# A change to a kernel

A Trainium2 kernel in Tile. Each change is traced through the code before it is run; then its result is given, and at the end why.

## The inputs

From the reference program:

~~~python
D_MODEL = 1024
BATCH = 1
SEQ = 128
DEPTH = 1
DEC_BATCH = 1
DEC_SEQ = 1024
PAST_LEN = 128
GRID_W = 64
GLA_HEADS = 4
GLA_DK = D_MODEL // 16
GLA_DV = D_MODEL // 8
GLA_LOWRANK = 16
GLA_GATE_NORM = 16.0
HGRN_HEADS = 4
HGRN_EXPAND = D_MODEL // 8
HGRN_DV = D_MODEL // 8
GLA_KW = GLA_HEADS * GLA_DK
GLA_VW = GLA_HEADS * GLA_DV
HGRN_KW = HGRN_HEADS * HGRN_EXPAND
HGRN_VW = HGRN_HEADS * HGRN_DV
IN_SIZES = (GLA_KW, GLA_KW, GLA_VW, GLA_VW, 2 * GLA_LOWRANK, HGRN_KW, 2 * HGRN_KW, HGRN_VW, HGRN_VW)
IN_WIDTH = GLA_KW * 2 + GLA_VW * 2 + 2 * GLA_LOWRANK + HGRN_KW * 3 + HGRN_VW * 2
FFN_HIDDEN = ((8 * D_MODEL // 3 + 127) // 128) * 128
CONV_W = 3
CHUNK = 16
EPS = 1e-6
kernel_name = 'hybrid_gla_hgrn2_diffusion_step'
_drawn_inputs = setup_inputs
def setup_inputs(seed: int = 0) -> dict:
    key = jax.random.key(seed)
    ks = jax.random.split(key, 24)
    n = lambda i, shape: jax.random.normal(ks[i], shape, jnp.float32)
    return {
        'x_prompt': n(0, (BATCH, SEQ, D_MODEL)),
        'x_sample': n(1, (DEC_BATCH, DEC_SEQ, D_MODEL)),
        'state_gla': 0.5 * n(2, (DEC_BATCH, DEPTH, 2, GLA_HEADS, GLA_DK, GLA_DV)),
        'state_hgrn': 0.5 * n(3, (DEC_BATCH, DEPTH, 2, HGRN_HEADS, HGRN_EXPAND, HGRN_DV)),
        'c': n(4, (DEC_BATCH, D_MODEL)),
        'c_ctx': n(5, (D_MODEL,)),
        'w_ada': 0.5 * D_MODEL ** -0.5 * n(6, (DEPTH, D_MODEL, 6 * D_MODEL)),
        'b_ada': 0.02 * n(7, (DEPTH, 6 * D_MODEL)),
        'norm1': 1.0 + 0.02 * n(8, (DEPTH, D_MODEL)),
        'norm2': 1.0 + 0.02 * n(9, (DEPTH, D_MODEL)),
        'w_in': D_MODEL ** -0.5 * n(10, (DEPTH, D_MODEL, IN_WIDTH)),
        'w_gla_up': GLA_LOWRANK ** -0.5 * n(11, (DEPTH, 2, GLA_LOWRANK, GLA_KW)),
        'b_gla': 0.1 * n(12, (DEPTH, 2, GLA_KW)),
        'hgrn_lb': 0.5 * n(13, (DEPTH + 1, 2, HGRN_KW)),
        'gla_norm': 1.0 + 0.02 * n(14, (DEPTH, GLA_DV)),
        'hgrn_norm': 1.0 + 0.02 * n(15, (DEPTH, HGRN_DV)),
        'w_out': D_MODEL ** -0.5 * n(16, (DEPTH, D_MODEL, D_MODEL)),
        'w_ffn_up': D_MODEL ** -0.5 * n(17, (DEPTH, D_MODEL, 2 * FFN_HIDDEN)),
        'ffn_conv': (CONV_W * CONV_W) ** -0.5 * n(18, (DEPTH, CONV_W, CONV_W, 2 * FFN_HIDDEN)),
        'b_ffn_conv': 0.02 * n(19, (DEPTH, 2 * FFN_HIDDEN)),
        'w_ffn_down': FFN_HIDDEN ** -0.5 * n(20, (DEPTH, FFN_HIDDEN, D_MODEL)),
        'final_norm': 1.0 + 0.02 * n(21, (D_MODEL,)),
    }
def setup_inputs(seed=0):
    import zlib
    import numpy as np
    out = dict(_drawn_inputs(seed))
    spreads = {}
    factors = {'state_gla': 8.0,
     'state_hgrn': 7.513,
     'norm2': 8.0,
     'gla_norm': 8.0,
     'hgrn_norm': 8.0,
     'b_ffn_conv': 8.0,
     'final_norm': 2.749}
    for name, (base, spread) in spreads.items():
        noise = np.random.default_rng([zlib.crc32(name.encode()), seed]).standard_normal(out[name].shape)
        drawn = base * np.exp(spread * noise) if base else spread * noise
        out[name] = __import__('jax').numpy.asarray(drawn.astype(out[name].dtype))
    for name, factor in factors.items():
        out[name] = (out[name] * factor).astype(out[name].dtype)
    return out
~~~

## The kernel

This version passes the check below. Parts that the changes do not touch are left out, as marked.

~~~python
from contextlib import ExitStack, nullcontext
from itertools import chain
import concourse.bass as bass
import concourse.tile as tile
from concourse import mybir
from concourse._compat import with_exitstack
F32 = mybir.dt.float32
F32R = mybir.dt.float32r
BF16 = mybir.dt.bfloat16
U8 = mybir.dt.uint8
AF = mybir.ActivationFunctionType
ALU = mybir.AluOpType
PSUM = bass.MemoryType.PSUM
DRAM = bass.MemoryType.DRAM
P = 128
D = 1024
NS = 1024
NT = 1152
NTILE = 9
KT = 8
BL = 384
NHID = 22
NPAIR = 11
HID = 2816
GRID = 64
# ... lines 26 to 30 left out
def aps(t, off, dims, p0=0, p1=P):
    b = t[p0:p1, off : off + 1]
    return bass.AP(b.tensor, b.offset, [list(b.ap[0])] + [list(d) for d in dims])
def flat(t):
    n = len(t.shape)
    if n == 2:
        return t
    names = " ".join("abcdef"[: n - 1])
    return t.rearrange(f"p {names} -> p ({names})")
@with_exitstack
def kernel_body(ctx: ExitStack, tc: tile.TileContext, ins, outs, stop=None):
    nc = tc.nc
    y_prompt, y_sample, new_gla, new_hgrn = outs
    def pool(stack, name, bufs, space=None, side=None):
# ... lines 45 to 49 left out
    anchor = {}
    def after(key):
        return tc.issue_after(anchor[key].ins) if key in anchor else nullcontext()
    def split_lo(eng, out, full, hi):
        return eng.tensor_tensor(out, full, hi.bitcast(F32), op=ALU.subtract)
# ... lines 55 to 57 left out
    rawp = pool(es_w, "raw", 2)
    wpa = {"h": pool(es_w, "wh", 3), "l": pool(es_w, "wl", 3)}
    dram = pool(ctx, "dram", 1, DRAM)
    masks = mixc.tile([P, 7, P], U8, name="masks")
    low_masks = mixc.tile([P, NLOW, LB], U8, name="low_masks")
    ident = const.tile([P, P], F32, name="ident")
    mhalf = const.tile([P, 1], F32, name="mhalf")
    nc.gpsimd.memset(mhalf, -0.5)
    one_c = const.tile([P, 1], F32, name="one_c")
    nc.gpsimd.memset(one_c, 1.0)
    scr_merged = [[dram.tile([P, 2, 2, BL], F32, name=f"scr_m{p}_{b}") for b in range(3)] for p in range(4)]
    scr_wo = [dram.tile([P, 2, D], F32, name=f"scr_wo{f}") for f in range(8)]
    scr_x1 = [dram.tile([P, D], F32, name=f"scr_x1_{t}") for t in range(NTILE)]
    scr_pre = [dram.tile([P, D], F32, name=f"scr_pre_{t}") for t in range(6)]
    scr_lr = [dram.tile([P, BL], F32, name=f"scr_lr{b}") for b in range(3)]
# ... lines 73 to 79 stand in the diff
    slots = {"w": [wpa], "raw": [rawp], "n": 0, "fixed": None, "raws": []}
    def turn(key):
        slots["n"] += 1
        return slots[key][slots["n"] // 2 % len(slots[key])]
    def next_raw():
        slots["raws"].append(slots["raws"].pop(0))
        return slots["raws"][-1]
    def load_w(srcs, shape, eng):
        if slots["fixed"]:
            raw = next_raw()
            hi, lo = slots["fixed"].pop(0)
            slots["fixed"].append((hi, lo))
        else:
            wp = turn("w")
            raw = turn("raw").tile([P] + shape, F32, name="raw", tag="raw")
            hi = wp["h"].tile([P] + shape, F32R, name="wh", tag="wh")
            lo = wp["l"].tile([P] + shape, F32R, name="wl", tag="wl")
        if isinstance(srcs, (list, tuple)):
            n = shape[-1] // len(srcs)
            for i, src in enumerate(srcs):
                anchor["load"] = nc.sync.dma_start(raw[..., i * n : (i + 1) * n], src)
        else:
            anchor["load"] = nc.sync.dma_start(raw, srcs)
        nc.scalar.activation(hi, raw, AF.Copy)
        split_lo(eng, lo, raw, hi)
        return hi, lo
# ... lines 106 to 108 left out
    def reload_w_out(f):
        slots["n"] += 1
        wp = turn("w")
        hi = wp["h"].tile([P, D], F32R, name="wh", tag="wh")
        lo = wp["l"].tile([P, D], F32R, name="wl", tag="wl")
        for i, t in enumerate((hi, lo)):
            nc.sync.dma_start(t.bitcast(F32), scr_wo[f][:, i, :])
        return hi, lo
    def w_cols(wap, c, eng):
        return load_w(wap[:, c : c + P].rearrange("(k p) c -> p k c", p=P), [KT, P], eng)
    def w_rows(wap, r, eng):
        return load_w(wap[r * P : (r + 1) * P, :], [D], eng)
    def w_wide(wap, cs, eng):
        n = 2 * P // len(cs)
        return [
            load_w(
                [wap[i * 512 : (i + 1) * 512, c : c + n].rearrange("(k p) c -> p k c", p=P) for c in cs],
                [4, 2 * P],
                eng,
# ... lines 128 to 173 left out
    lo_t, hi_t, lo_f, hi_f = slice(0, 512), slice(512, NS), slice(0, 512), slice(512, D)
    def row(c, fs):
        return w_down[c * P : (c + 1) * P, fs]
    PRODUCTS = {
        1: lambda j: (scr_g[2 * j][:, lo_t], row(2 * j, lo_f)),
        2: lambda j: (scr_g[2 * j + 1][:, lo_t], row(2 * j + 1, lo_f)),
        3: lambda j: (scr_s[j][:, 3], row(2 * j + 1, hi_f)),
# ... lines 181 to 194 left out
    for f in range(NHID):
# ... lines 196 to 200 left out
        slots = 0
# ... lines 202 to 230 left out
    rowp = pool(es0, "rows", 1)
# ... lines 232 to 239 left out
    def load_bias(gi, g):
# ... lines 241 to 243 left out
        for v in range(2):
            dst = bass.AP(t.tensor, t.offset + v * pitch, [[32 * pitch, 4], [1, 512]])
            nc.scalar.dma_start(dst, ins["b_ada"][0, gi * 2048 : (gi + 1) * 2048].rearrange("(j n) -> j n", j=4))
# ... lines 247 to 267 left out
    def ada_cols(g, js, dst):
# ... lines 269 to 271 left out
        for jj, j in enumerate(js):
            nc.vector.tensor_copy(dst[:, 4 * jj : 4 * jj + 4, :], pt[:, :, 32 * j : 32 * j + 2])
# ... lines 274 to 277 left out
    for nm, ap, n in (
        ("norm1", ins["norm1"].rearrange("o (k p) -> (o k) p", p=P), 8),
        ("norm2", ins["norm2"].rearrange("o (k p) -> (o k) p", p=P), 8),
        ("b_gla", ins["b_gla"].rearrange("o d (k p) -> (o d k) p", p=P), 4),
        ("lb", ins["hgrn_lb"].rearrange("l d (k p) -> (l d k) p", p=P), 16),
        ("gla_norm", ins["gla_norm"], 1),
# ... lines 284 to 294 left out
    def rstd_of(sq_pool, x, tag, junk=None):
# ... lines 296 to 300 left out
        anchor["pow"] = nc.gpsimd.tensor_tensor(st[:, 1:2], st[:, 0:1], mhalf[:, 0:1], op=ALU.pow)
# ... lines 302 to 306 left out
    for i in range(2):
# ... lines 308 to 310 left out
        for v in range(2):
            dst = bass.AP(t.tensor, t.offset + v * pitch, [[32 * pitch, 2], [1, 512]])
            nc.scalar.dma_start(
                dst, ins["b_ada"][0, 0:2048].rearrange("(j h n) -> h j n", j=2, h=2)[i]
# ... lines 315 to 349 left out
    s1 = [mixc.tile([P, 4, 2], F32, name=f"s1_{i}") for i in range(2)]
    b1 = [mixc.tile([P, 4, 2], F32, name=f"b1_{i}") for i in range(2)]
    def ada_first(i):
# ... lines 353 to 357 left out
        for v in range(2):
            nc.vector.scalar_tensor_tensor(
                s1[i][:, :, v],
# ... lines 361 to 371 left out
    nc.vector.tensor_tensor(lbt[:, 1, :], l0, lbt[:, 0, :], op=ALU.subtract)
    nc.vector.tensor_tensor(lbt[:, 2, :], l1, lbt[:, 0, :], op=ALU.subtract)
# ... lines 374 to 380 left out
    def modulate(g, xns, s, b, hi, lo, psum, tpool, lo_eng, each=None, t_act=(), kts=range(KT)):
        for kt in kts:
# ... lines 383 to 386 left out
            t = tpool.tile([P, BL], F32, name="tt", tag="tt")
            parts = [(0, BL, 1)] if g < 2 else [(0, 2 * P, 1), (2 * P, BL, 0)]
            for c0, c1, v in parts:
                if kt in t_act:
                    nc.scalar.activation(
                        t[:, c0:c1], pt[:, c0:c1], AF.Identity, scale=s(kt, v), bias=b(kt, v)
                    )
                    continue
                nc.vector.tensor_scalar(
                    t[:, c0:c1], pt[:, c0:c1], s(kt, v), b(kt, v), op0=ALU.mult, op1=ALU.add
                )
            h_, l_ = hi(kt, g), lo(kt, g)
            for (c0, c1, hp_), (_, _, lp_) in zip(h_, l_):
                nc.scalar.activation(hp_, t[:, c0:c1], AF.Copy)
                split_lo(lo_eng[kt % len(lo_eng)], lp_, t[:, c0:c1], hp_)
# ... lines 402 to 405 left out
    def proj_d(w, b):
        hi, lo = w
        ps = ps_mm.tile([P, BL], F32, name="mm", tag="mm")
        n = 0
        for kt in range(KT):
            for a, h in ((hi, h1h), (hi, h1l), (lo, h1h)):
# ... lines 412 to 416 left out
    def evac(ps, nm, scale=1.0):
        t = new_pj(nm)
        nc.scalar.activation(t, ps, AF.Copy, scale=scale)
        return t
    first_q, first_k = {}, {}
    for g in (2, 1, 0):
# ... lines 423 to 437 left out
        for i in range(2):
            if g == 2 and i == 1:
                ada_first(1)
            modulate(
                g,
                xns,
                lambda k, v: s1[k // 4][:, k % 4, v : v + 1],
# ... lines 445 to 474 left out
    s2 = const.tile([P, KT, 2], F32, name="s2")
# ... lines 476 to 490 left out
    def proj_d_steps(w, b, done):
        hi, lo = w
# ... lines 493 to 501 left out
    def proj_t_steps(w, t, done):
# ... lines 503 to 505 left out
        for kt in range(KT):
            hi, lo = w[kt // 4]
# ... lines 508 to 515 left out
    def cols_steps(into, nm, scale=1.0):
# ... lines 517 to 645 left out
    def part_cols(into, nm, scale=1.0):
# ... lines 647 to 659 left out
        for into, nm in ((m.f, "fj"), (m.bb, "bj"), (m.q, "qj")):
# ... lines 661 to 686 left out
    def gates(u, b):
        fb = fbp.tile([P, 2, BL], F32, name="fb", tag="fb")
        k = kp.tile([P, 2, BL], F32, name="k", tag="k")
        if u.gla:
# ... lines 691 to 702 left out
            with tc.issue_after(ld.ins):
                for d in range(2):
# ... lines 705 to 710 left out
                    anchor["exp"] = nc.scalar.activation(f, f, AF.Exp, scale=1.0 / 16.0)
            nc.scalar.activation(k[:, 0, :], u.k[b], AF.Copy)
# ... lines 713 to 723 left out
        k0 = flat(sp.tile([P, 3, P], F32, name="k0", tag="S"))
        nc.gpsimd.tensor_tensor(k0, k[:, 0, :], k[:, 1, :], op=ALU.add)
        return fb, k, k0
    def levels(u, b, fb, k, k0):
        q = u.q[b]
        Q = qp.tile([P, 2, BL], F32, name="Q", tag="Q")
        Qf_, kf_, ff_ = flat(Q), flat(k), flat(fb)
# ... lines 731 to 736 left out
        def mixed(src, lev):
            h, NB = halves(lev)
            t = mp.tile([P, BL], F32, name="m15", tag="m15")
            nc.scalar.activation(
                aps(t, 0, [[2 * h, NB], [h, 2], [1, h]]), aps(src, 0, [[2 * h, NB], [BL + h, 2], [1, h]]), AF.Copy
# ... lines 742 to 765 left out
        def burst(*parts):
            widths = [LB << max(lev - NLOW, 0) for lev, _, _ in parts]
            pss = [ps_lv.tile([P, 3 * sum(widths)], F32, name="lv", tag="lv") for _ in u.heads]
            strips, at = [], 0
            for w in widths:
                strips.append([ps[:, at : at + 3 * w].rearrange("p (i n) -> p i n", i=3) for ps in pss])
                at += 3 * w
            last = anchor.get("paced")
            with tc.high_priority(offset=BURST_AHEAD):
                for (lev, keys, src), got in zip(parts[::-1], strips[::-1]):
                    for i in range(3):
                        for j in range(P // LB):
                            js = slice(j * LB, (j + 1) * LB)
                            for ps, (r0, r1) in zip(got, u.heads):
                                with tc.issue_after(last.ins) if last is not None else nullcontext():
# ... lines 781 to 803 left out
        for SL_, ps in zip(SL, diag):
            nc.scalar.activation(SL_, ps, AF.Copy, scale=2.0 if u.gla else 1.0)
# ... lines 806 to 808 left out
        for lev in (1, 3, 5):
# ... lines 810 to 817 left out
            if lev == 3:
                for S_, SL_ in zip(S, SL):
                    for j in range(LB, P, LB):
                        nc.scalar.activation(S_[j : j + LB, :, j : j + LB], SL_[j : j + LB], AF.Copy)
# ... lines 822 to 827 left out
    def state_steps(u, b, k):
        tl = u.tot[b]
        for i in (2, 1, 0):
# ... lines 831 to 839 left out
            nc.scalar.activation(kts[:, d0:d1, :], pk[:, d0:d1, :], AF.Copy)
            yield "product", 0
            for d in need:
                for v, (r0, r1) in zip(u.v, u.heads):
                    anchor["mm"] = mm(pu[r0:r1, d, :], kts[:, d, r0:r1], v[:, c, :], start=True, stop=True, skip_group_check=True)
            if c == 8:
                for d in range(2):
                    o = stp.tile([P, P], F32, name="st", tag="st")
                    nc.scalar.activation(o, pu[:, d, :], AF.Copy)
                    nc.gpsimd.dma_start(u.new(d), o)
            else:
                if 0 in need:
                    u.stf[c + 1] = stp.tile([P, P], F32, name="st", tag="st")
                    nc.scalar.activation(u.stf[c + 1], pu[:, 0, :], AF.Copy)
# ... lines 854 to 868 left out
    def out_first(u, i, b):
# ... lines 870 to 872 left out
        for j in range(3):
# ... lines 874 to 876 left out
            anchor["mm"] = mm(o, S[:, j, :], u.v[i][:, c, :], start=True, stop=(c == 8))
            if c < 8:
                mm(o, Q[r0:r1, 1, cs], u.stf[c][r0:r1, :], start=False, stop=False)
                anchor["mm"] = mm(o, Q[r0:r1, 0, cs], u.stb[c][r0:r1, :], start=False, stop=True)
        return out_norm(u, po)
    def out_norm(u, po):
        on = (pjp if u is groups[5] else op_).tile([P, 3, P], F32, name="on", tag="pj" if u is groups[5] else "on")
# ... lines 884 to 888 left out
        for j in range(3):
            nc.scalar.activation(on[:, j, :], po[:, j, :], AF.Copy, scale=ss[:, 1, j : j + 1])
        return on
    def out_inter(u, b):
        Q = u.res[b][1]
        pos_ = [ps_o.tile([P, 3, P], F32, name="o", tag="o") for _ in u.heads]
        for j in range(2 if b == 2 else 3):
            c = 3 * b + j
            for d, st in ((1, u.stf[c]), (0, u.stb[c])):
                for po, (r0, r1) in zip(pos_, u.heads):
                    anchor["mm"] = mm(
# ... lines 900 to 907 left out
    def out_scores(u, b, pos_):
        for S_, v, po in zip(u.res[b][0], u.v, pos_):
            for j in range(3):
                anchor["mm"] = mm(
# ... lines 912 to 915 left out
    def out_second(u, i, b, on):
# ... lines 917 to 919 left out
        rs = flat(on)
        nc.vector.tensor_tensor(rs, pt, u.g[i][b], op=ALU.mult)
        if u is groups[5]:
            nc.scalar.activation(last_head[b][:, 0, :], rs, AF.Copy)
            split_lo(nc.vector, last_head[b][:, 1, :], rs, last_head[b][:, 0, :])
            return
        if u is groups[2] or u is groups[4]:
            hi = flat(vp.tile([P, NTILE, P], F32R, name="hi", tag="v"))[:, 0:BL]
        else:
            hi = op_.tile([P, BL], F32R, name="hi", tag="on")
        lo = rs.bitcast(F32R)
        nc.scalar.activation(hi, rs, AF.Copy)
        split_lo(nc.vector, lo, rs, hi)
        f = 2 * u.tau + i if u.gla else 4 + u.hd
        for j, part in enumerate((hi, lo)):
# ... lines 935 to 947 left out
        before = None
# ... lines 949 to 957 left out
    class Steps:
# ... lines 959 to 961 left out
        def step(self, kind, slot=99):
            if self.next is None or self.next[0] != kind or self.next[1] > slot:
# ... lines 964 to 972 left out
    def ada_load(spare=False):
        if ada_todo:
            g, kt, half = ada_todo.pop(0)
            if spare:
                piece = flat(vp.tile([P, NTILE, P], F32, name="v", tag="v"))[:, 0:1024]
                piece = piece.rearrange("p (j n) -> p j n", j=4)
            else:
                piece = rawp.tile([P, 4, 256], F32, name="raw", tag="raw")
            n0 = "ABC".index(g) * 2048
# ... lines 982 to 984 left out
    def ada_product():
# ... lines 986 to 999 left out
        if kt == KT - 1 and half == 1:
            modr[g] = rawp.tile([P, 512], F32, name="modr", tag="raw")
            load_bias("ABC".index(g), g)
# ... lines 1003 to 1008 left out
    def stream(goal, after):
        nonlocal streamed
        while streamed < goal:
            with tc.issue_after(after.ins) if after is not None else nullcontext():
# ... lines 1013 to 1018 left out
    for n, u in enumerate(groups):
# ... lines 1020 to 1024 left out
        if n == 5:
            anchor.pop("paced")
        for bi, b in enumerate(ORDER):
            fb, k, k0 = ready
            lv = levels(u, b, fb, k, k0)
            for slot in range(8):
                at = 8 * bi + slot
                last = anchor["mm"] = next(lv)
                if (2, 0, 6) <= (n, bi, slot) < (5, 0, 0) and slot % 2 == 0:
                    with tc.issue_after(last.ins):
# ... lines 1035 to 1037 left out
                with tc.issue_after(last.ins):
                    outs_.step("half", at)
                    states.step("product")
                if slot == 5 and (b > 0 or n < 5):
# ... lines 1042 to 1046 left out
                for part in range(2):
                    with tc.issue_after(last.ins):
                        if part == 0:
                            states.step("keys")
                        outs_.step("full", at)
                        if part == 1:
                            outs_.step("full", at)
                    goal = GOALS[n] + (GOALS[n + 1] - GOALS[n]) * (16 * bi + 2 * slot + part + 1) / 48
                    stream(goal, None if n == bi == 0 else anchor["mm"] if n == 5 else last)
                    if n < 5 and slot % 2 == 0 and part == 1:
                        anchor["paced"] = anchor["fill"]
# ... lines 1058 to 1063 left out
    for it in (states, outs_):
        while it.next is not None:
            it.step(it.next[0])
            tail += 1
            stream(GOALS[6] + REST_COLS * tail / 13, anchor["mm"])
    drain(steps)
    while ada_todo or ada_open:
        ada_load()
        ada_product()
    ran = {}
    def run(eng, fn):
        if ran.get("free"):
            return fn()
# ... lines 1077 to 1090 stand in the diff
                )
        def split(nm, place, keep):
            hi = fbp.tile([P, 512], F32R, name="up_hi", tag="fb")
            lo = fbp.tile([P, 512], F32R, name="up_lo", tag="fb") if keep else r[place].bitcast(F32R)
# ... lines 1095 to 1101 stand in the diff
        split("21", "21", True)
        in_place("22", "21", "22", ALU.add)
        split("11", "11", True)
        in_place("21", "11", "21", ALU.subtract)
        split("s3", "21", False)
        in_place("11", "22", "11", ALU.subtract)
        split("s1", "22", False)
        split("12", "12", True)
# ... lines 1110 to 1117 stand in the diff
    es_ps1.close()
    wpb = {"h": pool(es_w, "wh2", 1), "l": pool(es_w, "wl2", 1)}
    slots["w"] = [wpb]
    pos.update(end=n_out, slots=2)
    es_ps2 = ExitStack()
    ps_u = pool(es_ps2, "ps_u", 3, PSUM)
    ps_p = pool(es_ps2, "ps_p", 2, PSUM)
    es_e = ExitStack()
    acce = pool(es_e, "acce", 1, side="right")
    accs = {i: acce.tile([P, NT], F32, name=f"acc{i}") for i in (0, 2)}
    es_h2 = ExitStack()
    HB = {"h": {}, "l": {}}
    h2a = pool(es_h2, "h2a", 1, side="right")
    for nm in ("b11", "b21"):
        for x in "hl":
# ... lines 1133 to 1148 left out
    def gate_bc(t, js, v):
        for half, j in enumerate(js):
            pt = ps_p.tile([P, 512], F32, name="x", tag="x")
            rr = 32 * j + v
            run("pe", lambda: mm(pt, ident[:, rr : rr + 1].to_broadcast([P, P]), modr["B"], start=True, stop=True))
            run("act", lambda: nc.scalar.activation(t[:, half * 512 : (half + 1) * 512], pt, AF.Copy))
    def scaled(kt, v, dst, src):
        if kt % 2:
            run("act", lambda: nc.scalar.activation(
                dst, src, AF.Identity, scale=s2[:, kt, v : v + 1], bias=b2[:, kt, v : v + 1]
            ))
        else:
            run("dve", lambda: nc.vector.tensor_scalar(
                dst, src, s2[:, kt, v : v + 1], b2[:, kt, v : v + 1], op0=ALU.mult, op1=ALU.add
            ))
    pieces = (slice(0, 256), slice(256, 512))
    tmp = {i: accs[i][:, 0:1024].rearrange("p (k n) -> p k n", k=4) for i in accs}
    tt = nc.vector.tensor_tensor
    def rb(i, j, n):
        return RAW[i, j][:, :, pieces[n]]
    def token_sum(out, a, b):
        run("dve", lambda: tt(out, a, b, op=ALU.subtract))
    def half_hi(nm, n, raw):
        run("act", lambda: nc.scalar.activation(HB["h"][nm][:, :, pieces[n]], raw, AF.Copy))
    def half_lo(nm, n, raw):
        hi, lo = HB["h"][nm][:, :, pieces[n]], HB["l"][nm][:, :, pieces[n]]
        run("dve", lambda: split_lo(nc.vector, lo, raw, hi))
# ... lines 1176 to 1178 left out
    def load_xt(t):
# ... lines 1180 to 1182 left out
        else:
            xts[t] = rawp.tile([P, D], F32, name="xt2", tag="raw")
# ... lines 1185 to 1195 left out
    def mult(t):
        gated[t] = us[t] if t > 4 else new_xn(t)
        run("dve", lambda: tt(gated[t], us[t], gate1[0 if t == 8 else 1], op=ALU.mult))
    def add(t):
        run("dve", lambda: tt(xts[t], gated[t], xts[t], op=ALU.add))
        nc.gpsimd.dma_start(scr_x1[t], xts[t])
    def square(t):
        sts[t] = accs[0][:, 1024 + 2 * t : 1026 + 2 * t]
        run("act", lambda: nc.scalar.activation(gated[t], xts[t], AF.Square, accum_out=sts[t][:, 0:1]))
    def stat(t):
        st = sts[t]
        run("dve", lambda: nc.vector.tensor_scalar(st[:, 0:1], st[:, 0:1], 1.0 / D, EPS, op0=ALU.mult, op1=ALU.add))
        nc.gpsimd.tensor_tensor(st[:, 1:2], st[:, 0:1], mhalf[:, 0:1], op=ALU.pow)
    def norm(t):
        if t > 4:
            new_xn(t)
        run("act", lambda: nc.scalar.activation(xns[t], xts[t], AF.Copy, scale=sts[t][:, 1:2]))
    def turn3(g, kt):
        pt = turned[g, kt] = ps_p.tile([P, BL], F32, name="x", tag="x")
# ... lines 1215 to 1218 left out
        run("pe", fn)
# ... lines 1220 to 1226 left out
    def turn2(k2):
        pt = turned[2, k2] = ps_p.tile([P, 2, 256], F32, name="x", tag="x")
# ... lines 1229 to 1234 left out
        run("pe", fn)
    def modulate2(kt):
        scaled(kt, 1, RAW[kt // 4, 1][:, kt % 4, 256:512], turned[2, kt // 2][:, kt % 2, :])
    def turn_prompt():
        for q in range(2):
            pt = turned["p", q] = ps_p.tile([P, 4, P], F32, name="x", tag="x")
# ... lines 1241 to 1245 left out
            run("pe", fn)
    def modulate_prompt(kt):
        run("act", lambda: nc.scalar.activation(
            again["p"][:, kt, :], turned["p", kt // 4][:, kt % 4, :], AF.Identity, scale=s2[:, kt, 0:1], bias=b2[:, kt, 0:1]
        ))
    def head7(t):
# ... lines 1252 to 1260 left out
        run("pe", fn)
    HEADS = {6: (1, 2, 3, 4, 5, 6, 7, 0), 7: (0, 1, 2, 3, 4, 5, 6, 7), 8: (7, 3, 4, 5, 6, 1, 2, 0)}
    def heads(t, n0, n1):
        if n0 == 0:
            us[t] = ps_u.tile([P, D], F32, name="u", tag="u")
        def product(at):
            f = HEADS[t][at]
            for n, (a, wi) in enumerate(((0, 0), (0, 1), (1, 0))):
                lhs = last_head[2][:, a, (t - 6) * P : (t - 5) * P] if f == 7 else mhs_[t][:, f, a, :]
                for cs in (slice(0, 512), slice(512, D)):
                    last = mm(
                        us[t][:, cs], lhs, w_late[f][wi][:, cs], start=(at + n == 0), stop=(at == 7 and n == 2)
                    )
            return last
        for at in range(n0, n1):
            run("pe", lambda: product(at))
# ... lines 1277 to 1328 left out
    half_hi("b11", 0, rb(0, 0, 0))
    half_hi("b21", 0, rb(1, 0, 0))
# ... lines 1331 to 1350 left out
    half_hi("b11", 1, rb(0, 0, 1))
# ... lines 1352 to 1354 left out
    token_sum(tmp[0], rb(0, 1, 0), rb(0, 0, 0))
    half_hi("b21", 1, rb(1, 0, 1))
    stat(7)
    norm(7)
    token_sum(tmp[2], rb(1, 1, 0), tmp[0])
# ... lines 1360 to 1363 left out
    for nm in ("b22", "t2"):
        for x in "hl":
# ... lines 1366 to 1368 left out
    half_hi("b22", 0, rb(1, 1, 0))
# ... lines 1370 to 1381 left out
    half_hi("t2", 0, tmp[2])
# ... lines 1383 to 1391 left out
    for x in "hl":
# ... lines 1393 to 1395 left out
    half_hi("t1", 0, tmp[0])
    half_hi("t1", 1, rb(0, 0, 1))
    square(8)
    half_lo("t1", 0, tmp[0])
    stat(8)
    half_lo("t1", 1, rb(0, 0, 1))
    half_hi("b22", 1, rb(1, 1, 1))
    norm(8)
    ran["free"] = True
    turn_prompt()
    ran["free"] = False
# ... lines 1407 to 1412 left out
    W = {k: wup.tile([P, 9, 4, P], F32R, name=f"wu{k}") for k in "hl"}
# ... lines 1414 to 1416 left out
    tmp.update({i: accs[i][:, 0:1024].rearrange("p (k n) -> p k n", k=4) for i in (1, 3)})
# ... lines 1418 to 1421 left out
    def next_slots(now, before22):
        for x in range(4):
            r2, r1 = [now["s1"], before22], [now["s4"], now["21"]]
            new = dict(zip(("21", "22"), r2 if x % 2 == 0 else r2[::-1]))
            new.update(zip(("11", "12"), r1 if x < 2 else r1[::-1]))
            if (new["21"] < new["11"]) == (new["22"] < new["12"]):
                new.update(s1=now["11"], s4=now["s2"], s2=now["12"], s3=now["s3"])
# ... lines 1429 to 1431 left out
    def last_pairs(plan):
        u = plan[-1]
        free = (set(range(9)) - set(u.values())).pop()
        return [sorted(x) for x in ((u["s1"], free), (u["s4"], u["21"]), (u["11"], u["s2"]), (u["12"], u["s3"]))]
    def plan_slots(plan):
        if len(plan) == NHID:
# ... lines 1438 to 1442 left out
    SLOT = plan_slots([dict(zip(("21", "22", "11", "12", "s1", "s4", "s2", "s3"), (6, 7, 4, 0, 3, 8, 2, 5)))])
    def sorted_by_slot(c, names):
        return sorted(names, key=lambda nm: SLOT[c][nm])
    def at(c, nm):
        if nm in ("11", "12", "21", "22"):
            row = nm[0]
            return ra[:, 2 * (row == "2") + sorted_by_slot(c, (row + "1", row + "2")).index(nm)]
        return sr[:, 0 if nm == "s1" else 3 if nm == "s3" else 1 + sorted_by_slot(c, ("s4", "s2")).index(nm)]
    def load_row(c, row):
        for half in range(2):
            c0 = c * P if row == 1 else HID + c * P
            nc.sync.dma_start(
                at(c, f"{row}{half + 1}"),
                w_up[half * 512 : (half + 1) * 512, c0 : c0 + P].rearrange("(k p) c -> p k c", p=P),
            )
    def split_slots(c, names, eng, both=False):
        names = sorted_by_slot(c, names)
        ss = [SLOT[c][nm] for nm in names]
        t = ra if names[0][0] in "12" else sr
        first = {"11": 0, "12": 0, "21": 2, "22": 2, "s1": 0, "s4": 1, "s2": 1, "s3": 3}[names[0]]
        raw = flat(t[:, first : first + len(ss)])
        dims = [[1, 512]] if len(ss) == 1 else [[(ss[1] - ss[0]) * 512, 2], [1, 512]]
        hi, lo = (aps(flat(W[k]), ss[0] * 512, dims) for k in "hl")
        if len(ss) == 2:
            raw = raw.rearrange("p (s n) -> p s n", s=2)
        first = nc.scalar.activation(hi, raw, AF.Copy)
        last = split_lo(eng, lo, raw, hi)
        return (first, last) if both else last
    def weight_sums(c, eng):
        r = {nm: at(c, nm) for nm in SLOT[c]}
        eng.tensor_tensor(r["s1"], r["21"], r["22"], op=ALU.add)
        eng.tensor_tensor(r["s2"], r["s1"], r["11"], op=ALU.subtract)
        eng.tensor_tensor(r["s4"], r["12"], r["s2"], op=ALU.subtract)
        return eng.tensor_tensor(r["s3"], r["11"], r["21"], op=ALU.subtract)
    def up_product(dst, c, a, b, start, stop):
        n = 0
        for kt in range(4):
            for x, y in (("h", "h"), ("h", "l"), ("l", "h")):
                last = mm(
                    dst,
                    w_slot(c, a, x)[:, kt, :],
                    HB[y][b][:, kt, :],
                    start=(start and n == 0),
                    stop=(stop and n == 11),
                    skip_group_check=True,
                )
                n += 1
        return last
    W0 = again["late"].tile([P, 2, 2, 4, P], F32R, name="w0", tag="mh7")
    W0 = {x: W0[:, i] for i, x in enumerate("hl")}
    def w_slot(c, nm, x):
# ... lines 1494 to 1515 stand in the diff
    def token_work():
        token_sum(tmp[3], rb(1, 1, 1), rb(0, 0, 1))
        half_hi("t2", 1, tmp[3])
        half_lo("t2", 0, tmp[2])
        half_lo("t2", 1, tmp[3])
        half_lo("b22", 1, rb(1, 1, 1))
        for n in range(2):
            token_sum(tmp[n], rb(1, 1, n), rb(0, 1, n))
        new_tiles("t3", 0)
    def prompt_work():
        for kt in range(KT):
            modulate_prompt(kt)
# ... lines 1528 to 1536 stand in the diff
        run("dve", lambda: tt(F[:, 0:512], F[:, 0:512], copies["p1"], op=ALU.add))
# ... lines 1538 to 1543 stand in the diff
    token_work()
    HB["h"]["p"] = again["late"].tile([P, KT, P], F32R, name="ph", tag="gate")
    copies = {"u2": u2p5[:, 0], "p5": u2p5[:, 1], "p1": p1_t}
    def conv_tiles(c):
        if c < 2:
            ab = (2 * c, 2 * c + 1)
        elif c % 2 == 0:
            ab = (used[c - 2][1], used[c - 1][1])
        else:
            ab = (used[c - 3][0], used[c - 2][0])
        used.append(ab)
        return accs[ab[0]], accs[ab[1]]
    used = []
    def token_sums(j):
        e, o = gs[2 * j], gs[2 * j + 1]
        t = ss_t
        nc.gpsimd.tensor_tensor(t[:, 0], e[:, hi_t], o[:, hi_t], op=ALU.subtract)
        nc.gpsimd.tensor_tensor(t[:, 1], t[:, 0], e[:, lo_t], op=ALU.subtract)
        nc.gpsimd.tensor_tensor(t[:, 2], e[:, lo_t], e[:, hi_t], op=ALU.subtract)
# ... lines 1563 to 1570 left out
        sums_todo.append(lambda: nc.gpsimd.dma_start(sums[i], src))
    def sum_add(i, src):
        for q in range(0, P, 32):
            qs = slice(q, q + 32)
            sums_todo.append(lambda qs=qs: nc.gpsimd.dma_start(sums[i][qs], src[qs], accum_op=ALU.add))
    sum_copy(0, halves[0][1])
    sum_copy(2, halves[1][1])
    sum_add(0, halves[0][0])
    sum_add(2, halves[0][1])
    sum_copy(1, sums[0])
    sum_add(1, halves[1][1])
    sum_copy(3, sums[1])
    sum_add(3, halves[1][0])
# ... lines 1584 to 1590 stand in the diff
        a3 = acc[:, 0:NS].rearrange("p (r c) -> p r c", c=GRID)
        for dy in (-1, 0, 1):
            for dx in (-1, 0, 1):
                if dy == 0 and dx == 0:
                    continue
                r0, r1 = max(ra, -dy), min(rb, NROW - dy)
                c0, c1 = max(0, -dx), min(GRID, GRID - dx)
                o = a3[:, r0:r1, c0:c1]
                last = nc.vector.scalar_tensor_tensor(
                    o,
                    u3[:, r0 + dy : r1 + dy, c0 + dx : c1 + dx],
                    wc(3 * (dy + 1) + dx + 1),
                    o,
# ... lines 1604 to 1607 left out
    def conv_prompt(pp, ch, acc):
        wc = lambda t: convc[:, t * 44 + ch : t * 44 + ch + 1]
        bc = vcol[:, col["conv_b"] + ch : col["conv_b"] + ch + 1]
        nc.scalar.activation(acc[:, NS:NT], pp, AF.Identity, bias=bc, scale=wc(4))
        for dx in (-1, 1):
            c0, c1 = max(0, -dx), min(P, P - dx)
            o = acc[:, NS + c0 : NS + c1]
            nc.vector.scalar_tensor_tensor(
                o, pp[:, c0 + dx : c1 + dx], wc(3 + dx + 1), o, op0=ALU.mult, op1=ALU.add
            )
    u, pks = {}, {}
    def chained(fn):
        run("pe", fn)
    def copy(c, nm, src):
        fn = lambda: nc.scalar.activation(copies[nm], src, AF.Copy)
        return run("act", fn) if c == 0 else fn()
    def up(c, p):
        if p in (2, 3, 5):
            Z, Y = u[c][0][:, 0:512], u[c][0][:, 512:NS]
        else:
            X = u[c][1][:, 0:512]
        chained(
            {
                1: lambda: up_product(X, c, "11", "b11", True, False),
                2: lambda: up_product(Z, c, "12", "b21", True, True),
                3: lambda: up_product(Y, c, "s4", "b22", False, True),
                4: lambda: up_product(X, c, "22", "t4", False, True),
                5: lambda: up_product(Y, c, "s1", "t1", True, False),
                6: lambda: up_product(X, c, "s2", "t2", False, False),
                7: lambda: up_product(X, c, "s3", "t3", False, False),
# ... lines 1638 to 1641 left out
        elif p == 1:
            copy(c, "p1", X)
        elif p == 6:
            copy(c, "u2", X)
    def up_prompt(c, half):
        pk = pks[c]
        a, b = sorted(SLOT[c][f"{row}{half + 1}"] for row in (1, 2))
        def products():
            for kt in range(4):
                for n, (h, x) in enumerate((("h", "h"), ("h", "l"), ("l", "h"))):
                    last = mm(
                        pk,
                        HB[h]["p"][:, 4 * half + kt, :],
                        aps(flat(W[x]), a * 512 + kt * P, [[(b - a) * 512, 2], [1, P]]),
                        start=(half + kt + n == 0),
                        stop=(half == 1 and kt == 3 and n == 2),
                        skip_group_check=True,
                    )
            return last
        chained(products)
    def prompt_columns(c):
        pp = ps_p.tile([P, 2, P], F32, name="x", tag="x")
        def turned():
            for i in range(2):
                last = nc.tensor.transpose(pp[:, i, :], pt_t[:, i * P : (i + 1) * P], ident)
            return last
        chained(turned)
        up_first = SLOT[c]["21"] < SLOT[c]["11"]
        conv_prompt(pp[:, 1 if up_first else 0, :], c, acc[c][0])
        conv_prompt(pp[:, 0 if up_first else 1, :], 22 + c, acc[c][1])
    def second_half(c):
        accg, accu = acc[c]
        with tc.issue_after(anchor["conv"].ins):
# ... lines 1675 to 1679 left out
        if sums_todo and c > 0:
            with tc.issue_after(last.ins):
# ... lines 1682 to 1685 left out
    for c in range(NHID + 1):
        n = c + 1 if c + 1 < NHID else None
        if c < NHID:
            acc[c] = conv_tiles(c)
            u[c] = [ps_u.tile([P, NS], F32, name="u", tag="u")]
        if c == 0:
            u[0].append(ps_u.tile([P, NS], F32, name="u", tag="u"))
            for p in (1, 2):
                up(0, p)
        if c < NHID:
            up(c, 5)
        if c == 0:
            prompt_work()
        if c > 0:
            prompt_columns(c - 1)
            up(c - 1, 4)
# ... lines 1702 to 1710 stand in the diff
            up(c, 3)
            u[c].append(ps_u.tile([P, NS], F32, name="u", tag="u"))
            up(c, 1)
        pks[c] = ps_p.tile([P, 2 * P], F32, name="x", tag="x")
        if c > 0:
            up_prompt(c, 0)
        up(c, 6)
# ... lines 1718 to 1727 stand in the diff
            first_sums()
            up(c, 7)
        else:
            nc.vector.tensor_tensor(F[:, 0:512], F[:, 0:512], copies["p1"], op=ALU.add)
            nc.vector.tensor_tensor(F[:, 512:NS], F[:, 512:NS], copies["u2"], op=ALU.add)
        up_prompt(c, 1)
        if c == 0:
# ... lines 1735 to 1752 stand in the diff
    es_h2.close()
    es_e.close()
    es_wo.close()
    es3.close()
    es_ps2.close()
    ps_d = [pool(ctx, f"ps_d{i}", 2, PSUM) for i in range(4)]
    ps_b, ps_c = (ps_d[1], ps_d[3]), (ps_d[0], ps_d[2])
    wpc = pool(ctx, "wh3", 1, side="right")
    slots["fixed"] = [tuple(flat(W[k][:, a : a + 2]) for k in "hl") for a, _ in last_pairs(SLOT)]
    slots["fixed"] += [tuple(wpc.tile([P, D], F32R, name=f"w{k}{i}") for k in "hl") for i in range(3)]
    slots["raws"] = [flat(t[:, 2 * i : 2 * i + 2]) for t in (ra, sr) for i in range(2)]
    slots["raws"] += [wpc.tile([P, D], F32, name=f"raw{i}") for i in range(2)]
# ... lines 1765 to 1774 left out
    def load_gates():
        with tc.issue_after(anchor["load"].ins):
            nc.sync.dma_start(modr["C"], scr_mod["C"])
    def make_gates():
        for v in (1, 0):
            gate2[v] = gpp.tile([P, D], F32, name=f"gate2_{v}")
            for half in range(2):
                pt = ps_c[half].tile([P, 512], F32, name="yb", tag="yb")
                rr = 32 * (2 + half) + v
                with tc.issue_after(anchor["down"].ins):
                    mm(pt, ident[:, rr : rr + 1].to_broadcast([P, P]), modr["C"], start=True, stop=True)
                nc.scalar.activation(gate2[v][:, HF[half]], pt, AF.Copy)
    g_ph = gpp.tile([P, NHID, P], F32R, name="g_ph")
    g_pl = gpp.tile([P, NHID, P], F32R, name="g_pl")
    ys, sq = {}, {}
    def split_prompt():
        for c0 in range(0, NHID, 8):
            n = min(8, NHID - c0)
            raw = next_raw()[:, 0 : n * P].rearrange("p (c t) -> p c t", c=n)
            for i in range(n):
                nc.sync.dma_start(raw[:, i, :], scr_g[c0 + i][:, NS:NT])
            cs = slice(c0, c0 + n)
            nc.scalar.activation(g_ph[:, cs], raw, AF.Copy)
            split_lo(nc.vector, g_pl[:, cs], raw, g_ph[:, cs])
    def load_y(t):
        ys[t] = yp.tile([P, D], F32, name=f"y{t}", tag=f"y{4 if t == 8 else t}")
        with tc.issue_after(anchor["load"].ins):
# ... lines 1802 to 1811 left out
    def finish(t, first):
# ... lines 1813 to 1819 left out
        nc.scalar.activation(y[:, HF[first]], y[:, HF[first]], AF.Copy, scale=q[:, 3:4])
# ... lines 1821 to 1826 left out
    def load_norm():
        with tc.issue_after(anchor["load"].ins):
            nc.sync.dma_start(fn, ins["final_norm"].rearrange("(o d) -> o d", o=1).to_broadcast([P, D]))
    def product(banks, start, stop, done, tail=0, beside={}):
        for js in [(j,) for j in range(NPAIR - tail)] + ([tuple(range(NPAIR - tail, NPAIR))] if tail else []):
# ... lines 1832 to 1834 left out
            for i in range(4):
                ts_ = slice(i * P, (i + 1) * P)
                for j, w in zip(js, ws):
                    for n, (a, b) in enumerate(((0, 0), (0, 1), (1, 0))):
                        anchor["down"] = mm(
# ... lines 1840 to 1848 left out
    def copy_bank(into, nm):
        def done(i):
            into[i] = cp.tile([P, 512], F32, name=nm, tag=nm)
            nc.scalar.activation(into[i], xb[i], AF.Copy)
# ... lines 1853 to 1856 left out
    p1, u2, u3 = {}, {}, {}
    product(xb, True, False, copy_bank(p1, "p1"), beside={6: load_gates, 10: make_gates})
# ... lines 1859 to 1869 left out
    product(yb, True, True, with_copy(0, 0, yb, p1, ALU.add), beside=beside)
    product(xb, False, False, copy_bank(u2, "u2"))
    next_w()
    yb = bank(ps_c, "yb")
    for c in range(NHID):
        hi, lo = next_w()
        if c == 4:
            load_y(8)
        for n, (a, w) in enumerate(((g_ph, hi), (g_ph, lo), (g_pl, hi))):
            for half in range(2):
                mm(yb[half], a[:, c, :], w[:, HF[half]], start=(c == 0 and n == 0), stop=(c == NHID - 1 and n == 2))
# ... lines 1881 to 1885 left out
    product(xb, False, False, copy_bank(u3, "p1"), beside={2 + 2 * i: lambda t=4 + i: load_y(t) for i in range(4)})
    for i in range(4):
        add_gated(i, 1, u2[i], ALU.subtract)
    yb = bank(ps_c, "yb")
    product(yb, True, False, with_copy(4, 1, yb, u3, ALU.subtract))
# ... lines 1891 to 1926 left out
    ins = {
        n: nc.dram_tensor(f"in_{n}_dram", s, dt, kind="ExternalInput").ap() for n, (s, dt) in shapes.items()
    }
# ... lines 1930 to 1934 left out
def kernel(**inputs):
    import numpy as np
    import concourse.bacc as bacc
    from concourse.bass_utils import run_bass_kernel_spmd as run
# ... lines 1939 to 1943 left out
    r = run(nc, [{f"in_{n}_dram": a for n, a in arrays.items()}], core_ids=[0])
    return tuple(r.results[0][f"out_{i}_dram"] for i in range(len(_OUTS)))
~~~

## The check

Each version is built for the chip and then run in the instruction-level simulator with its race detector on. The run must end, and the outputs must be finite and agree with the reference within bounds. A version can fail by a data race, a semaphore race, a deadlock, NaN or inf, wrong values, a read of memory that it has not written, or a refusal by the build. The simulator fills memory that was never written with NaN and refuses most reads of bytes that still belong to an earlier tile. Tile gives a tile its slot at its first write; tiles of one tag take their slots in the order in which the code first writes them, while other ready work may be reordered; a deadlock over slots is found when the kernel is built. The race detector takes semaphore waits and drains, with what follows from them, as order. Queue order serves between TensorE's matmuls and transposes, except in the row-tile case below; on another engine it does not order a compute instruction's write after an earlier compute instruction's read, whatever the distance. It also counts as data races, when nothing orders them, two engines on one PSUM bank and 32-partition quadrant, reads included; two matmuls from different row tiles of one tiling mode into one bank and quadrant; and two Pool instructions in which different Q7 cores both read or both write the same 16 partitions, the cores being counted from each operand's start partition. A wait on an engine's compute instruction covers its earlier compute instructions. Most reads of SBUF or PSUM bytes last written under another tensor's name are refused, padding included.

## Change 1, to the kernel above

~~~diff
--- before.py
+++ after.py
@@ -73,7 +73,7 @@
     scr_mod = {g: dram.tile([P, 512], F32, name=f"scr_mod{g}") for g in "BC"}
     scr_g = [dram.tile([P, NT], F32, name=f"scr_g{c}") for c in range(NHID)]
     scr_s = [dram.tile([P, 4, 512], F32, name=f"scr_s{j}") for j in range(NPAIR)]
-    scr_up = [[dram.tile([P, 8, 512], F32, name=f"scr_up{c}{x}") for x in "hl"] for c in range(2)]
+    scr_up = [dram.tile([P, 8, 512], F32, name=f"scr_up{x}") for x in "hl"]
     scr_t = [dram.tile([NPAIR, P, 512], F32, name=f"scr_t{i}") for i in range(4)]
     def x_src(t):
         return ins["x_prompt"][0] if t == 8 else ins["x_sample"][0, t * P : (t + 1) * P, :]
@@ -1077,14 +1077,14 @@
         with tc.issue_after(ran[eng].ins) if eng in ran else nullcontext():
             ran[eng] = fn()
     UP0 = ("11", "12", "21", "22", "s1", "s2", "s4", "s3")
-    def prepare_up(c):
+    def prepare_up():
         r = {}
         for row in (1, 2):
             t = rawp.tile([P, 2, 512], F32, name="up0", tag="raw")
             for half in range(2):
                 nm = f"{row}{half + 1}"
                 r[nm] = t[:, half]
-                c0 = (row - 1) * HID + c * P
+                c0 = (row - 1) * HID
                 nc.sync.dma_start(
                     r[nm].rearrange("p (k c) -> p k c", k=4),
                     w_up[half * 512 : (half + 1) * 512, c0 : c0 + P].rearrange("(k p) c -> p k c", p=P),
@@ -1095,7 +1095,7 @@
             run("act", lambda: nc.scalar.activation(hi, r[place], AF.Copy))
             run("dve", lambda: split_lo(nc.vector, lo, r[place], hi))
             for i, t in enumerate((hi, lo)):
-                nc.gpsimd.dma_start(scr_up[c][i][:, UP0.index(nm)], t.bitcast(F32))
+                nc.gpsimd.dma_start(scr_up[i][:, UP0.index(nm)], t.bitcast(F32))
         def in_place(to, a, b, op):
             run("dve", lambda: nc.vector.tensor_tensor(r[to], r[a], r[b], op=op))
         split("22", "22", True)
@@ -1110,8 +1110,7 @@
         in_place("12", "12", "11", ALU.subtract)
         split("s2", "11", False)
         split("s4", "12", False)
-    for c in range(2):
-        prepare_up(c)
+    prepare_up()
     es1.close()
     es_t.close()
     modr.clear()
@@ -1494,22 +1493,16 @@
         if c == 0 and nm[0] == "1":
             return W0[x][:, int(nm[1]) - 1]
         return W[x][:, SLOT[c][nm]]
-    def load_first(c, nm, dst=None):
+    def load_first(nm, dst=None):
         for i, x in enumerate("hl"):
-            to = dst[x] if dst else W[x][:, SLOT[c][nm]]
-            nc.sync.dma_start(flat(to).bitcast(F32), scr_up[c][i][:, UP0.index(nm)])
-    def next_weights(c, names):
-        if c == 1:
-            for nm in names:
-                load_first(c, nm)
-        else:
-            split_slots(c, names, nc.gpsimd)
+            to = dst[x] if dst else W[x][:, SLOT[0][nm]]
+            nc.sync.dma_start(flat(to).bitcast(F32), scr_up[i][:, UP0.index(nm)])
     for nm in ("11", "12"):
-        load_first(0, nm, {x: w_slot(0, nm, x) for x in "hl"})
+        load_first(nm, {x: w_slot(0, nm, x) for x in "hl"})
+    load_row(1, 2)
+    load_row(1, 1)
     for nm in ("s1", "s2", "s4", "22", "21", "11", "s3", "12"):
-        load_first(0, nm)
-    load_row(2, 2)
-    load_row(2, 1)
+        load_first(nm)
     def new_tiles(nm, i):
         for x, j in (("h", 0), ("l", 1)):
             HB[x][nm] = h2a.tile([P, 4, 512], F32R, name=f"{nm}{x}", tag=f"r{i}{j}")
@@ -1528,9 +1521,25 @@
         copy(0, "p5", u[0][0][:, 512:NS])
         run("act", lambda: nc.scalar.activation(HB["h"]["p"], again["p"], AF.Copy))
         run("dve", lambda: split_lo(nc.vector, HB["l"]["p"], again["p"], HB["h"]["p"]))
+        run("dve", lambda: second_sum("s1", "21", "22", ALU.add, nc.vector))
         for n in range(2):
             half_hi("t3", n, tmp[n])
             half_lo("t3", n, tmp[n])
+    def second_sum(to, a, b, op, eng):
+        return eng.tensor_tensor(at(1, to), at(1, a), at(1, b), op=op)
+    def second_weights():
+        def split(*names):
+            run("act", lambda: split_slots(1, names, nc.gpsimd, both=True)[0])
+        split("11", "12")
+        second_sum("s2", "s1", "11", ALU.subtract, nc.gpsimd)
+        second_sum("s4", "12", "s2", ALU.subtract, nc.gpsimd)
+        split("s2", "s4")
+        split("21", "22")
+        load_row(2, 2)
+        second_sum("s3", "11", "21", ALU.subtract, nc.gpsimd)
+        split("s3")
+        load_row(2, 1)
+        weight_sums(2, nc.gpsimd)
     def first_sums():
         F = u[0][0]
         new_tiles("t4", 1)
@@ -1538,6 +1547,12 @@
         for n in range(2):
             token_sum(tmp[2 + n], rb(1, 0, n), tmp[2 + n])
             half_hi("t4", n, tmp[2 + n])
+            if n == 0:
+                slot = SLOT[1]["s1"]
+                hi, lo = (flat(W[x][:, slot]) for x in "hl")
+                raw = flat(at(1, "s1"))
+                run("act", lambda: nc.scalar.activation(hi, raw, AF.Copy))
+                run("dve", lambda: split_lo(nc.vector, lo, raw, hi))
         run("dve", lambda: tt(F[:, 512:NS], F[:, 512:NS], copies["u2"], op=ALU.add))
         for n in range(2):
             half_lo("t4", n, tmp[2 + n])
@@ -1584,7 +1599,7 @@
     def conv_rows(u, ch, acc, ra=0, rb=NROW):
         wc = lambda t: convc[:, t * 44 + ch : t * 44 + ch + 1]
         bc = vcol[:, col["conv_b"] + ch : col["conv_b"] + ch + 1]
-        nc.scalar.activation(
+        anchor["rows"] = nc.scalar.activation(
             acc[:, ra * GRID : rb * GRID], u[:, ra * GRID : rb * GRID], AF.Identity, bias=bc, scale=wc(4)
         )
         u3 = u.rearrange("p (r c) -> p r c", c=GRID)
@@ -1702,9 +1717,9 @@
             second_half(c - 1)
         if c == NHID:
             break
-        if n:
-            next_weights(n, ("21", "22"))
-            if 2 < n + 1 < NHID:
+        if c and n:
+            split_slots(n, ("21", "22"), nc.gpsimd)
+            if n + 1 < NHID:
                 load_row(n + 1, 2)
         if c > 0:
             up(c, 2)
@@ -1718,10 +1733,10 @@
         if c == 0:
             up(c, 3)
             up_prompt(c, 0)
-        if n:
-            next_weights(n, ("s1",))
-            next_weights(n, ("11", "12"))
-            if 2 < n + 1 < NHID:
+        if c and n:
+            split_slots(n, ("s1",), nc.gpsimd)
+            split_slots(n, ("11", "12"), nc.gpsimd)
+            if n + 1 < NHID:
                 load_row(n + 1, 1)
         F, S = u[c]
         if c == 0:
@@ -1735,18 +1750,20 @@
             late = again["late"].tile([P, 2304], F32, name="late", tag="mh7")
             ss_t = late[:, 0:2048].rearrange("p (i n) -> p i n", i=4)
             pt_t = late[:, 2048:2304]
-        nc.scalar.activation(pt_t, pks[c], AF.Copy)
+        copy_pt = lambda: nc.scalar.activation(pt_t, pks[c], AF.Copy)
+        run("act", copy_pt) if c == 0 else copy_pt()
         if c > 0 and n:
-            next_weights(n, ("s2", "s4"))
+            split_slots(n, ("s2", "s4"), nc.gpsimd)
         if c > 0:
             up(c, 7)
         add_s = lambda: nc.vector.tensor_tensor(S[:, 512:NS], S[:, 0:512], copies["p5"], op=ALU.add)
         run("dve", add_s) if c == 0 else add_s()
         anchor["conv"] = conv_rows(F, c, acc[c][0])
         if c == 0:
-            next_weights(n, ("s2", "s4"))
-        if n:
-            next_weights(n, ("s3",))
+            ran["act"] = anchor["rows"]
+            second_weights()
+        elif n:
+            split_slots(n, ("s3",), nc.gpsimd)
             if n + 1 < NHID:
                 weight_sums(n + 1, nc.gpsimd)
     es_t1.close()
~~~

### Trace

1. The diff, hunk by hunk.
- `scr_up`: from a 2x2 list of DRAM tiles to `[h, l]`, each `[P, 8, 512]`, named `scr_uph` and `scr_upl`.
- `prepare_up`: loses its channel argument, and `c0` becomes `(row - 1) * HID`. It writes `scr_up[i]` and is called once. Tags `raw` and `fb` see fewer tiles.
- `load_first`: loses `c` and serves channel 0 only. `next_weights` is removed. `load_row(1, 2)` and `load_row(1, 1)` replace `load_row(2, ..)` and fill `ra`.
- `prompt_work`: adds a VectorE add into `at(1, "s1")`.
- `second_weights`: new. It uses `ra`, `sr`, slots of `W` and GpSimd sums.
- `first_sums`: adds the hi/lo split of channel 1's `s1`.
- `conv_rows`: stores `anchor["rows"]`.
- Main loop: `split_slots` runs only for c > 0, `pt_t` is copied under `run("act", ...)` at c = 0, and `second_weights()` runs once.

2. `scr_up`. Channel 0 had `c0 = (row - 1) * HID + 0`, so the address is unchanged. The eight names in `UP0` are written by the eight `split` calls: 22, 21, 11, s3, s1, 12, s2, s4. The reads are 11 and 12 into `W0`, then all eight into `W`. Every byte read has a writer under the same tile name. Nothing printed reads `scr_up[1]` as a channel any more, because `next_weights` was its only reader. This closes.

3. Does the removed second call leave a tile or wait missing? `prepare_up(1)` only took later tiles of `raw` and `fb` and wrote its own DRAM tiles. Its consumer `load_first(1, ..)` is gone with it, so no wait is orphaned.

4. Slots of `W` for channel 1. Channel 0 has 21:6, 22:7, 11:4, 12:0, s1:3, s4:8, s2:2, s3:5, and slot 1 is free. By `next_slots`, rows 21 and 22 take `now["s1"]` = 3 and `before22`. Rows 11 and 12 take 8 and 6. The printed branch gives s1 = 4, s4 = 2, s2 = 0, s3 = 5.

5. Does the early `s1` split overwrite a weight still wanted? On the printed branch it writes slot 4, channel 0's "11". The products of `up` read `W0` for that name, and `up_prompt(0, 0)` reads slot 4 of `W`. At c = 0 `up_prompt(c, 0)` is traced before `first_sums()`, so the write is a tracked WAR after it. This closes.

6. The remaining slots are written in `second_weights`, traced after `up(0, 7)`, `up(0, 6)`, `up(0, 3)`, `up(0, 5)` and `up_prompt(0, 1)`. Those are the readers of slots 5, 2, 8, 3 and 0, and of 7 through the prompt product; slot 6 is read by `up_prompt(0, 0)`. All of them precede it in program order, so Tile draws the WAR edges. `up(1, 5)` comes at the next trip and reads `s1` after its split.

7. Who writes channel 1's raw bytes first? `load_row(1, 2)` fills `ra[:, 2]` and `ra[:, 3]`, and `load_row(1, 1)` fills `ra[:, 0]` and `ra[:, 1]`. The VectorE `second_sum("s1", "21", "22", ALU.add, ...)` reads slots 2 and 3 and writes `sr[:, 0]`. The split in `first_sums` reads `sr[:, 0]` after that. `prompt_work()` is called before `first_sums()` at c = 0, so nothing unwritten is read. The allocation of `ra` and `sr` is left out, so their footprint cannot be summed, but neither grows by any printed line.

8. Legality. The new sums are fp32 `[P, 4, 128]` or `[P, 512]` SBUF operands, all starting at partition 0, on VectorE or GpSimd. No Pool operand is in PSUM. The full 128 partitions map each Q7 core to its own 16, so no two cores share partitions. The split of `s1` uses ScalarE Copy, then VectorE subtract, a form used elsewhere.

9. `run` and `ran["act"] = anchor["rows"]`. `conv_rows(F, 0, ...)` has just stored a ScalarE instruction, and the later splits are put behind it on ScalarE. All these edges point backwards in program order. `copy_pt` is likewise behind earlier ScalarE work. No cycle is formed. `run` takes the first of the pair from `split_slots(..., both=True)[0]`, which is the activation, so the engine matches.

10. `second_weights`, line by line, with `ra` contents.
- Start: `ra[0..1]` = channel 1 row 1, `ra[2..3]` = channel 1 row 2, `sr[0]` = s1 of channel 1.
- `split("11", "12")`: reads `ra[0..1]`.
- s2 = s1 - 11, then s4 = 12 - s2, into `sr[1..2]`. This agrees with `weight_sums`.
- `split("s2", "s4")`, then `split("21", "22")` reads `ra[2..3]`.
- `load_row(2, 2)`: c = 2, row = 2, so `c0 = HID + 256`. It writes `at(2, "21")` and `at(2, "22")`.
- `second_sum("s3", "11", "21", ALU.subtract, nc.gpsimd)`: reads `at(1, "11")` and `at(1, "21")`.

11. Is `at(2, "2x")` a different place from `at(1, "21")`? `at` returns `ra[:, 2 * (row == "2") + index]`. There is no term in `c` except the order within the pair. For row "2" the index is 0 or 1, so the two loads of channel 2 cover both `ra[:, 2]` and `ra[:, 3]`. `at(1, "21")` is one of those two, whatever the slot order. It has been overwritten in program order.

12. Does any schedule rescue the old bytes? The read is traced after the DMA write to the same bytes, so Tile makes it a RAW dependency and the sum waits for the load. The result is deterministic: s3 = W11 of channel 1 minus a row-2 block of channel 2. It is ordered, so it is not a race, and the bytes are written, so no read is refused.

13. Compare the main loop. There `weight_sums(n + 1)` forms all four sums, `s3` among them, before the next trip's `load_row(n + 1, 2)` overwrites row 2. The new function breaks that for `s3` only. `load_row(2, 1)` comes after the sum and its split, so the "11" operand is intact.

14. Where does the wrong `s3` go? `split("s3")` puts it into `W` at `SLOT[1]["s3"]`, and `up(1, 7)` runs `up_product(X, c, "s3", "t3", False, False)`. X is part of S for channel block 1; F took its copies of X before this product. The error is the product of t3 with the difference of two independent weight blocks, as large as a true product term. It enters a block of 128 of the 2816 hidden units, passes through the conv and gate, and enters all sample rows through `w_ffn_down`. It is far above the rounding that the hi/lo split guards. The values stay finite.

15. `weight_sums(2, nc.gpsimd)` at the end reads channel 2's complete rows and overwrites `sr` after channel 1's splits in program order. At c = 1, `split_slots(2, ...)` then finds the right data. Channels 2 and later are sound.

16. Weighing. The printed lines show no cycle, race, unwritten read or illegal operand. One fault is certain on every schedule: `load_row(2, 2)` precedes the `s3` sum that still needs channel 1's row 2. The forecast is a run that ends with finite but wrong values in `y_sample`.

Verdict before the run: it gives wrong values (chance of passing: 3 in 100).

### Result

The version deadlocked.

~~~text
DeadlockException: Deadlock detected!
Tile t4h_10434 (needed by I-10438, InstActivation from kernel.py::1171) is waiting for a slot of tag 'r10' of pool 'h2a' (bufs=1); all of that tag's slots are held by rb10_9796.
If the tiles on a line above must be live at the same time, raise bufs= for their tag or give some of them another tag.
  line 1960, in kernel: build(nc, {n: (a.shape, mybir.dt.from_np(a.dtype)) for n, a in arrays.items()})
  line 1950, in build: with tile.TileContext(nc, schedule_with_timeline_sim=True) as tc:
~~~

## Trying a fix

`t4h_10434` needs tag `r10`, whose only buffer `rb10_9796` holds; `I-10438` is the activation in `half_hi`, so `half_hi("t4", 0, ...)` cannot start until `token_sum` has read `rb(1, 0, 1)`. The change's `if n == 0:` block puts the `s1` copy behind that activation in the `run("act", ...)` chain, its `split_lo` behind the copy by data, and the second `token_sum` behind `split_lo` in the `run("dve", ...)` chain. That closes the cycle. The repair must issue both readers of `rb10` before the `s1` subtract; running the block at `n == 1` does so and keeps the early split. Steps 10 to 12 name a second, still hidden slip: `load_row(2, 2)` overwrites channel 1's "21" before the `s3` sum, so it moves below that sum.

~~~diff
--- before.py
+++ after.py
@@ -1536,6 +1536,6 @@
         split("s2", "s4")
         split("21", "22")
+        second_sum("s3", "11", "21", ALU.subtract, nc.gpsimd)
         load_row(2, 2)
-        second_sum("s3", "11", "21", ALU.subtract, nc.gpsimd)
         split("s3")
         load_row(2, 1)
@@ -1548,5 +1548,5 @@
             token_sum(tmp[2 + n], rb(1, 0, n), tmp[2 + n])
             half_hi("t4", n, tmp[2 + n])
-            if n == 0:
+            if n == 1:
                 slot = SLOT[1]["s1"]
                 hi, lo = (flat(W[x][:, slot]) for x in "hl")
~~~

Both `token_sum` calls now precede the `s1` subtract on VectorE, so `rb10` is released without needing any `t4` activation, and the cycle is gone. Channel 1's `s3` is formed from its own row 2 before the reload. No tile or byte is added. What remains is the left-out slot plan and the placing of `ra` and `sr`: another wait in the `run` chains could have been hidden by the first deadlock, though the printed edges show none. Chance of passing: 85 in 100.

The patched version passed the check.

The pass confirms that the build orders the patched version and that its values stay within bounds; it was not run on a chip. The patch cures the deadlock. It gives up placing the `s1` split between the two `half_hi` calls and starts `load_row(2, 2)` later. By the printed edges, placing both `token_sum` calls before the first `half_hi` would also break the cycle. The word "must" in the try is too strict: with the block before the loop, the `s1` subtract could precede both calls and no cycle would form. Its "both readers" are the two `token_sum` calls; `rb10` also has earlier readers, such as `half_hi("b21", 1, rb(1, 0, 1))`. The `s3` hunk was never run alone, so the run does not prove it necessary.

## Why change 1 failed

By the check's terms a tile takes its slot at its first write, so a later read of the old holder must not wait on that write. Before the change, nothing on the VectorE chain between the two `token_sum` calls needed a ScalarE result behind `half_hi`. For the second fault the rule is program order: Tile makes a read wait for the overwrite traced before it and does not restore older bytes.

On a chip. The build stops while the instructions are being ordered, so no program exists and nothing reaches a chip.

The trace in hindsight. Step 9 went wrong where it says "No cycle is formed." It followed `ran["act"]` at `conv_rows` but not the two `run` calls inside the `first_sums` loop, and it left out slot release, an edge from a later read to an earlier first write. Steps 5, 7 and 8 visited that split only for overwritten slots, first writers and legality. The loop, the tag `r{i}{j}` in `new_tiles` and `rb(1, 0, n)` in both trips pointed to the cycle; step 16 repeated the denial and wrongly forecast a run that ends.

Step 6 is incomplete: `up(0, 4)` reads channel 0's "22" in slot 7 and is traced at c = 1, after `second_weights`. Of the slots worked out in step 4, none is 7; `before22` is not settled by printed lines. The patched version passed with that order unchanged.

Steps 10 to 14 name a second fault, `load_row(2, 2)` before the `s3` sum. By the code it is real, but the failing version was not run, since the build stopped first. The patched version moves the load below the sum.

To carry over. When instructions chained per engine are inserted between two reads of a tile whose single slot a new tile will take, add the slot release to the dependency graph. Check whether the later read now waits, through engine chains or data dependencies, on the new tile's first write.
